# DRAM layout, load split, compute steps and store schedule of the hand-synchronised multiply and GELU kernel

A Trainium2 kernel in Tile, reviewed for correctness before it was run.

## The reference

~~~python
import numpy as np
def setup_inputs():
    batch, dim = 1024, 4096
    return {
        "x": np.random.randn(batch, dim).astype(np.float32),
        "y": np.random.randn(batch, dim).astype(np.float32),
    }
def reference(x: np.ndarray, y: np.ndarray) -> np.ndarray:
    z = x * y
    return (0.5 * z * (1 + np.tanh(np.sqrt(2 / np.pi) * (z + 0.044715 * z ** 3)))).astype(np.float32)
import numpy as _np_drawn
_drawn = setup_inputs
def setup_inputs():
    _np_drawn.random.seed(50398192)
    return _drawn()
~~~

## The kernel before

This version passed the check below.

~~~python
from contextlib import ExitStack
import concourse.bass as bass
import concourse.tile as tile
from concourse import bass_utils, mybir
from concourse._compat import with_exitstack
F32 = mybir.dt.float32
GELU = mybir.ActivationFunctionType.Gelu_apprx_tanh
PIECES = [(0, 1280), (1280, 17664), (17664, 32768)]
Y_LOADS = [(1280, 17664, 4056), (17664, 32768, 0), (0, 1280, 15104)]
Y_FREE = [0, 3, 4]
STEPS = [[4096] * 4, [2048] * 7 + [768], [1280]]
STORES = [(1280, 17664), (17664, 32768), (0, 1280)]
Y_BUF = 20440
def _hoist(nc, issued):
    here = nc.cur_bb.bb.instructions
    first = nc.main_func.blocks[0].instructions
    for ins in issued:
        del here[next(k for k, i in enumerate(here) if i is ins or i.name == ins.name)]
    engine = issued[0].engine
    at = next(
        k
        for k, i in enumerate(first)
        if i.engine == engine and type(i).__name__ == "InstDrain"
    )
    first[at:at] = issued
@with_exitstack
def kernel_body(
    ctx: ExitStack,
    tc: tile.TileContext,
    x: bass.AP,
    y: bass.AP,
    out: bass.AP,
):
    nc = tc.nc
    P = nc.NUM_PARTITIONS
    def columns(t, a, b):
        flat = t.flatten_outer_dims().rearrange("r c -> (r c)")
        pa, pb = next(q for q in PIECES if q[0] <= a and b <= q[1])
        return flat[P * pa : P * pb].rearrange("(p c) -> p c", p=P)[:, a - pa : b - pa]
    tc.close()
    tc.compile()
    xs = nc.alloc_sbuf_tensor("xs", [P, PIECES[-1][1]], F32).ap()
    ys = nc.alloc_sbuf_tensor("ys", [P, Y_BUF], F32).ap()
    sem_x = [nc.alloc_semaphore(f"sem_x{i}") for i in range(len(PIECES))]
    sem_y = [nc.alloc_semaphore(f"sem_y{i}") for i in range(len(Y_LOADS))]
    sem_mul = nc.alloc_semaphore("sem_mul")
    sem_act = nc.alloc_semaphore("sem_act")
    sem_o = [nc.alloc_semaphore(f"sem_o{i}") for i in range(len(STORES))]
    def load_x(i, engine=nc.sync):
        a, b = PIECES[i]
        return engine.dma_start(out=xs[:, a:b], in_=columns(x, a, b)).then_inc(sem_x[i], 16)
    def load_y(i):
        a, b, r = Y_LOADS[i]
        return nc.sync.dma_start(
            out=ys[:, r : r + b - a], in_=columns(y, a, b)
        ).then_inc(sem_y[i], 16)
    _hoist(nc, [load_x(0).ins])
    _hoist(nc, [load_x(1, nc.scalar).ins])
    nc.sync.wait_ge(sem_x[0], 16)
    load_y(0)
    load_x(2)
    for i in range(1, len(Y_LOADS)):
        if Y_FREE[i]:
            nc.sync.wait_ge(sem_mul, Y_FREE[i])
        load_y(i)
    n = 0
    done = {}
    for i, (a, b, r) in enumerate(Y_LOADS):
        for j, (xa, xb) in enumerate(PIECES):
            if xa <= a < xb:
                nc.vector.wait_ge(sem_x[j], 16)
        nc.vector.wait_ge(sem_y[i], 16)
        c = a
        for w in STEPS[i]:
            nc.vector.tensor_mul(
                out=xs[:, c : c + w],
                in0=xs[:, c : c + w],
                in1=ys[:, r + c - a : r + c - a + w],
            ).then_inc(sem_mul, 1)
            n += 1
            done[c + w] = n
            nc.scalar.wait_ge(sem_mul, n)
            nc.scalar.activation(
                out=xs[:, c : c + w], in_=xs[:, c : c + w], func=GELU
            ).then_inc(sem_act, 1)
            c += w
    for i, (a, b) in enumerate(STORES):
        if i == 0:
            nc.sync.wait_ge(sem_y[-2], 16)
        nc.sync.wait_ge(sem_act, done[b])
        nc.sync.dma_start(out=columns(out, a, b), in_=xs[:, a:b]).then_inc(sem_o[i], 16)
    for i in range(len(STORES) - 1):
        nc.sync.wait_ge(sem_o[i], 16)
    nums = sorted(s.num for s in [*sem_x, *sem_y, *sem_o[:-1], sem_mul, sem_act])
    assert nums == list(range(nums[0], nums[-1] + 1))
    nc.sync.sem_clear(range(nums[0], nums[-1] + 1))
    nc.sync.wait_ge(sem_o[-1], 16).then_inc(sem_o[-1], -16)
_INS = ['x', 'y']
_OUTS = [((1024, 4096), 'float32')]
def kernel(**inputs):
    import numpy as _np
    import concourse.bacc as _bacc
    import concourse.tile as _tile
    from concourse import mybir as _mybir
    from concourse.bass_utils import run_bass_kernel_spmd as _run
    nc = _bacc.Bacc("TRN2", target_bir_lowering=False, num_devices=1)
    arrays, args = {}, []
    for name in _INS:
        a = _np.ascontiguousarray(inputs[name])
        if a.dtype.kind in "iu":
            a = a.astype(_np.int64)
        arrays[f"in_{name}_dram"] = a
        args.append(nc.dram_tensor(f"in_{name}_dram", a.shape, _mybir.dt.from_np(a.dtype), kind="ExternalInput").ap())
    for i, (shape, dtype) in enumerate(_OUTS):
        dt = _mybir.dt.from_np(_np.dtype(dtype))
        args.append(nc.dram_tensor(f"out_{i}_dram", shape, dt, kind="ExternalOutput").ap())
    with _tile.TileContext(nc) as tc:
        kernel_body(tc, *args)
    r = _run(nc, [arrays], core_ids=[0])
    got = tuple(r.results[0][f"out_{i}_dram"] for i in range(len(_OUTS)))
    return got[0]
~~~

## The change

The kernel computes the tanh-approximated GELU of x * y with all of x resident in SBUF and y passing through a smaller reused buffer. This version views DRAM as two equal halves of 16384 columns per partition. A 1280-column head of x is loaded first, and y arrives in three loads that reuse the buffer as the multiplies free it. Output then leaves in two large stores instead of three, and the first store is held until the second y load has been consumed, so that it does not compete with the loads.

~~~diff
--- before.py
+++ after.py
@@ -4,13 +4,13 @@
 from concourse import bass_utils, mybir
 from concourse._compat import with_exitstack
 F32 = mybir.dt.float32
 GELU = mybir.ActivationFunctionType.Gelu_apprx_tanh
-PIECES = [(0, 1280), (1280, 17664), (17664, 32768)]
-Y_LOADS = [(1280, 17664, 4056), (17664, 32768, 0), (0, 1280, 15104)]
-Y_FREE = [0, 3, 4]
-STEPS = [[4096] * 4, [2048] * 7 + [768], [1280]]
-STORES = [(1280, 17664), (17664, 32768), (0, 1280)]
+HALF = 16384
+HALVES = [(0, HALF), (HALF, 2 * HALF)]
+HEAD = 1280
+Y_LOADS = [(0, 16384, 4056, 0), (16384, 28672, 0, 3), (28672, 32768, 12288, 4)]
+STEPS = [[4096] * 4, [2048] * 6, [2048, 1280, 768]]
 Y_BUF = 20440
 def _hoist(nc, issued):
     here = nc.cur_bb.bb.instructions
     first = nc.main_func.blocks[0].instructions
@@ -34,42 +34,41 @@
     nc = tc.nc
     P = nc.NUM_PARTITIONS
     def columns(t, a, b):
         flat = t.flatten_outer_dims().rearrange("r c -> (r c)")
-        pa, pb = next(q for q in PIECES if q[0] <= a and b <= q[1])
-        return flat[P * pa : P * pb].rearrange("(p c) -> p c", p=P)[:, a - pa : b - pa]
+        ha, hb = next(h for h in HALVES if h[0] <= a and b <= h[1])
+        return flat[P * ha : P * hb].rearrange("(p c) -> p c", p=P)[:, a - ha : b - ha]
     tc.close()
     tc.compile()
-    xs = nc.alloc_sbuf_tensor("xs", [P, PIECES[-1][1]], F32).ap()
+    xs = nc.alloc_sbuf_tensor("xs", [P, 2 * HALF], F32).ap()
     ys = nc.alloc_sbuf_tensor("ys", [P, Y_BUF], F32).ap()
-    sem_x = [nc.alloc_semaphore(f"sem_x{i}") for i in range(len(PIECES))]
+    sem_x = [nc.alloc_semaphore(f"sem_x{i}") for i in range(3)]
     sem_y = [nc.alloc_semaphore(f"sem_y{i}") for i in range(len(Y_LOADS))]
     sem_mul = nc.alloc_semaphore("sem_mul")
     sem_act = nc.alloc_semaphore("sem_act")
-    sem_o = [nc.alloc_semaphore(f"sem_o{i}") for i in range(len(STORES))]
-    def load_x(i, engine=nc.sync):
-        a, b = PIECES[i]
-        return engine.dma_start(out=xs[:, a:b], in_=columns(x, a, b)).then_inc(sem_x[i], 16)
-    def load_y(i):
-        a, b, r = Y_LOADS[i]
-        return nc.sync.dma_start(
+    sem_o = [nc.alloc_semaphore(f"sem_o{i}") for i in range(2)]
+    def load_x(a, b, sem, engine=nc.sync):
+        return engine.dma_start(out=xs[:, a:b], in_=columns(x, a, b)).then_inc(sem, 16)
+    def load_y(i, engine=nc.sync):
+        a, b, r, _ = Y_LOADS[i]
+        return engine.dma_start(
             out=ys[:, r : r + b - a], in_=columns(y, a, b)
         ).then_inc(sem_y[i], 16)
-    _hoist(nc, [load_x(0).ins])
-    _hoist(nc, [load_x(1, nc.scalar).ins])
+    _hoist(nc, [load_x(0, HEAD, sem_x[0]).ins])
+    _hoist(nc, [load_x(HEAD, HALF, sem_x[1], nc.scalar).ins])
     nc.sync.wait_ge(sem_x[0], 16)
     load_y(0)
-    load_x(2)
+    load_x(*HALVES[1], sem_x[2])
     for i in range(1, len(Y_LOADS)):
-        if Y_FREE[i]:
-            nc.sync.wait_ge(sem_mul, Y_FREE[i])
+        nc.sync.wait_ge(sem_mul, Y_LOADS[i][3])
         load_y(i)
     n = 0
-    done = {}
-    for i, (a, b, r) in enumerate(Y_LOADS):
-        for j, (xa, xb) in enumerate(PIECES):
-            if xa <= a < xb:
-                nc.vector.wait_ge(sem_x[j], 16)
+    for i, (a, b, r, _) in enumerate(Y_LOADS):
+        if i == 0:
+            nc.vector.wait_ge(sem_x[0], 16)
+            nc.vector.wait_ge(sem_x[1], 16)
+        if i == 1:
+            nc.vector.wait_ge(sem_x[2], 16)
         nc.vector.wait_ge(sem_y[i], 16)
         c = a
         for w in STEPS[i]:
             nc.vector.tensor_mul(
@@ -77,25 +76,25 @@
                 in0=xs[:, c : c + w],
                 in1=ys[:, r + c - a : r + c - a + w],
             ).then_inc(sem_mul, 1)
             n += 1
-            done[c + w] = n
             nc.scalar.wait_ge(sem_mul, n)
             nc.scalar.activation(
                 out=xs[:, c : c + w], in_=xs[:, c : c + w], func=GELU
             ).then_inc(sem_act, 1)
             c += w
-    for i, (a, b) in enumerate(STORES):
-        if i == 0:
-            nc.sync.wait_ge(sem_y[-2], 16)
-        nc.sync.wait_ge(sem_act, done[b])
+    first = len(STEPS[0])
+    nc.sync.wait_ge(sem_act, first)
+    nc.sync.wait_ge(sem_mul, first + 1)
+    for i, done in enumerate((first, n)):
+        a, b = HALVES[i]
+        nc.sync.wait_ge(sem_act, done)
         nc.sync.dma_start(out=columns(out, a, b), in_=xs[:, a:b]).then_inc(sem_o[i], 16)
-    for i in range(len(STORES) - 1):
-        nc.sync.wait_ge(sem_o[i], 16)
-    nums = sorted(s.num for s in [*sem_x, *sem_y, *sem_o[:-1], sem_mul, sem_act])
+    nc.sync.wait_ge(sem_o[0], 16)
+    nums = sorted(s.num for s in [*sem_x, *sem_y, sem_o[0], sem_mul, sem_act])
     assert nums == list(range(nums[0], nums[-1] + 1))
     nc.sync.sem_clear(range(nums[0], nums[-1] + 1))
-    nc.sync.wait_ge(sem_o[-1], 16).then_inc(sem_o[-1], -16)
+    nc.sync.wait_ge(sem_o[1], 16).then_inc(sem_o[1], -16)
 _INS = ['x', 'y']
 _OUTS = [((1024, 4096), 'float32')]
 def kernel(**inputs):
     import numpy as _np
~~~

## The check

The check is the build for the chip, then a run in the instruction-level simulator with its race detector on. The run must end, and the outputs must be finite and agree with the reference within bounds. The ways it can end:

A. it passes
B. a data race: two accesses to the same memory (SBUF, PSUM or DRAM) that nothing orders, a PSUM bank conflict among them
C. a semaphore race: a wait that different increments can meet, or an increment or clear that is not ordered with a wait and can change what the wait sees
D. deadlock or hang: instructions wait on each other for ever, whether the build finds the cycle, the simulator stops, or the run times out
E. NaN or inf turns up in an output or on the way
F. wrong values: finite, but they differ from the reference by more than the check allows
G. a read of memory that was never written or still holds another tile's data, or an access out of bounds
H. the build refuses the kernel: no space, an operand or instruction that the hardware rules do not allow, or a check of the builder such as low-precision accumulation
I. the chip stops the program with an error

## The review, before the run

**Layout.** `columns` maps a range inside one half to `flat[P * ha : P * hb]`, viewed as 128 rows of 16384. Every call stays inside one half: x uses 0–1280, 1280–16384 and 16384–32768; y uses 0–16384, 16384–28672 and 28672–32768; out uses the two halves. x, y and out share this mapping, so an element keeps its partition and column throughout. The two halves cover 128 × 32768 = 4194304 elements, the whole tensor. Some loads are now strided in DRAM, but each row is still one contiguous run. The longest run is 65536 bytes, which the earlier version already moved.

**Space.** `xs` takes 131072 bytes per partition and `ys` takes 20440 × 4 = 81760. The sum is 212832, unchanged from the version that passed.

**Reuse of `ys`.** This is the place that deserves the least trust. Load 0 fills 4056–20440. Its four multiplies read 4056–8152, 8152–12248, 12248–16344 and 16344–20440.
- Load 1 writes 0–12288. That reaches 40 columns into the third read, and it waits for `sem_mul` at 3.
- Load 2 writes 12288–16384. That covers most of the third read and 40 columns of the fourth, and it waits for 4.
- Loads 1 and 2 meet at 12288 without overlapping.
- Load 0's own writes are ordered before both. Vector waits for `sem_y[0]` before the first multiply, and sync waits for the multiplies.

Both thresholds are exact.

**Reads of `xs` and `ys`.** The first multiply reads columns 0–4096, which two x loads fill. The `i == 0` branch waits for both `sem_x[0]` and `sem_x[1]`. The `i == 1` branch waits for `sem_x[2]`, which covers the whole second half, so the third y group needs no further x wait. Each group waits for its own `sem_y[i]` at 16, and each of these semaphores belongs to one DMA. The steps sum to 16384, 12288 and 4096, matching the load widths, so nothing unwritten is read and no column is skipped.

**Multiply to activation to store.** Each activation waits for `sem_mul` at its own number and works in place on the same columns. The counts are 4 + 6 + 3 = 13. Store 0 reads columns 0–16384 after `sem_act` reaches 4, which is the four activations of the first half. Store 1 waits for 13. All `sem_mul` increments come from vector in order and all `sem_act` increments from scalar in order, so a threshold identifies one instruction. The two stores write disjoint DRAM.

**Progress.** Sync issues load 0 of y and the second half of x before it waits for `sem_mul` at 3. Both y reloads are issued before it waits for `first + 1`, which is 5. Multiply 5 needs `sem_x[2]` and `sem_y[1]`, both already issued. No store is needed by any load or multiply, so there is no cycle.

**Clear.** The list `[*sem_x, *sem_y, sem_o[0], sem_mul, sem_act]` is nine consecutively allocated semaphores, and the assertion holds. `sem_o[1]` is allocated last and is excluded. Before the clear, sync has waited for `sem_act` at 13, which follows every scalar wait, every multiply and every vector wait, and through them every load's increments. It has also waited for `sem_o[0]`. `sem_o[1]` is awaited and decremented by 16 at the end.

**Hoisting.** The two hoisted loads are still one per engine, depend on nothing and use their own semaphores. `load_x` takes the semaphore explicitly now, and all three calls pass it. No name removed by the change is still referenced.

**Numerics.** The function and dtype are unchanged. Only the split points of elementwise work moved.

Chances: A 0.95, B 0.015, C 0.01, D 0.005, E 0.002, F 0.005, G 0.003, H 0.008, I 0.002.

Forecast: A

## The result

The version passed the check. It also gave the right result on a Trainium2 chip.

## Why

The regions of `ys` come from `Y_LOADS = [(0, 16384, 4056, 0), (16384, 28672, 0, 3), (28672, 32768, 12288, 4)]`. For loads 1 and 2 the fourth field is the `sem_mul` count that sync waits for in `nc.sync.wait_ge(sem_mul, Y_LOADS[i][3])`; load 0's field is not used.

- Load 0 fills 4056–20440, and four multiplies of 4096 columns read it. The third reads 12248–16344 and the fourth reads 16344–20440.
- Load 1 writes 0–12288. It reaches 40 columns into the third read, so 3 is the least safe count. With 2, those 40 columns could be overwritten while that multiply still read them.
- Load 2 writes 12288–16384. It reaches 40 columns into the fourth read, so 4 is the least safe count. With 3, the same hazard would arise there.

Neither smaller count was run.

The first multiply reads x columns 0–4096, which two loads fill: 0–1280 and 1280–16384. The branch `if i == 0:` therefore waits for `sem_x[0]` and also for `sem_x[1]`. The earlier test, `if xa <= a < xb`, waits only for the piece that holds a group's first column. Carried over to the new x loads, it would have waited for the head alone, and nothing would have ordered the load of columns 1280–4096 before the read. That form was not run.

The third group has no x wait of its own. Its columns, 28672–32768, belong to the same x load as the second group's, and vector already waited for `sem_x[2]` at `if i == 1:`, earlier in its program order.

The store loop `for i, done in enumerate((first, n)):` uses 4 and 13, the numbers of activations that finish each half. All `sem_act` increments come from scalar's activations, in issue order. Each activation follows its multiply through `nc.scalar.wait_ge(sem_mul, n)`. The steps sum to 16384, 12288 and 4096, so both halves are fully computed at those counts.

Sync's extra wait, `nc.sync.wait_ge(sem_mul, first + 1)`, stands after both y reloads in sync's code. Multiply 5 needs `sem_x[2]` and `sem_y[1]`, whose DMAs sync has already issued. The reloads' own waits at 3 and 4 depend only on y load 0 and the first-half x loads. No cycle forms. Had the extra wait stood before the reloads, sync would have held back the issue of load 1, which multiply 5 itself needs.

The values hold because x, y and out all go through the same `columns`, which cuts DRAM at the halves. Which element lands in which partition and column differs from the earlier version, but it differs alike for all three tensors. A store cut at the old pieces, with loads cut at the halves, would have put finite values in wrong places.

`sem_clear` covers nine semaphores. Before it, sync has waited for `sem_act` at 13 and for `sem_o[0]` at 16. Activation 13 comes after every multiply, every vector and scalar wait, and all six loads. `sem_o[1]` stays outside the range and is lowered by 16 after its own wait.

The result shows that the order as a whole passed the simulator with its race detector and one chip run. It does not show how much slack each wait has, nor whether the change made the kernel faster; no time is printed.

## On a chip

The chip run also gave the right result, so for that run the question is answered; other timings of the DMAs and engines remain untested. The Trainium skill's page "DMA: Bandwidth & Descriptors" says that only the full count of 16 means all data has landed, and that two DMAs in flight on one semaphore can satisfy a wait early. The code gives each DMA its own semaphore and waits for 16, so its waits on DMAs do not rest on lucky arrival.

## The review in hindsight

The forecast was right. The deciding step was the overlap arithmetic under "Reuse of `ys`", which found that load 1 "reaches 40 columns into the third read" and load 2 "40 columns of the fourth", and matched each overlap against its threshold. The second useful step was noticing that the first multiply spans two x loads and that "The `i == 0` branch waits for both `sem_x[0]` and `sem_x[1]`". The review also closed the clear by tracing activation 13 back to every earlier wait and load.

One small inexactness lies in the intent, not the review: it says the first store is held until the second y load "has been consumed". As to this load, the wait for `first + 1` proves only that it landed and that the first of its six multiplies finished. Correctness does not depend on the difference, since store 0 reads only the first half of `xs`.

## What to carry to other kernels

When a change moves the cut points of loads, recompute which loads each compute step spans, and check that a wait exists for every one of them, not only for the load that holds the step's first column. For a buffer reused at an offset, write out the column ranges and check that the awaited count covers the last overlapping reader; here 40 columns decided both thresholds. Check that loads and stores still share one DRAM mapping, and that any added wait stands, in its engine's code, after everything that this engine itself must issue for the awaited instruction.
